# A change to a kernel

A Trainium2 kernel in Tile. Each change is traced through the code before it is run; then its result is given, and at the end why.

## The inputs

From the reference program:

~~~python
D_MODEL = 1024
BATCH = 1
SEQ = 256
DEPTH = 2
HEAD_DIM = 64
ROT_DIM = HEAD_DIM // 4
ROPE_THETA = 500000.0
NORM_EPS = 1e-6
NEG_INF = -1e30
MOBA_HEADS = 8
MOBA_BLOCK = 256
MOBA_TOPK = 3
MOBA_Q_CHUNK = 32
NSA_HEADS = 8
NSA_KV_HEADS = 2
NSA_GROUP = NSA_HEADS // NSA_KV_HEADS
NSA_CMP_LEN = 32
NSA_CMP_STRIDE = 16
NSA_CMP_HIDDEN = 256
NSA_SEL_BLOCK = 64
NSA_SEL_TOPK = 16
NSA_WINDOW = 512
NSA_Q_CHUNK = 32
NSA_FORCE = 1e4
DIFF_HEADS = 8
DIFF_QK_DIM = HEAD_DIM
DIFF_V_DIM = 2 * HEAD_DIM
DIFF_Q_CHUNK = 128
FFN_HIDDEN = -(-8 * D_MODEL // (3 * 256)) * 256
MOBA_W = MOBA_HEADS * HEAD_DIM
NSA_Q_W = NSA_HEADS * HEAD_DIM
NSA_KV_W = 3 * 2 * NSA_KV_HEADS * HEAD_DIM
NSA_GATE_W = 3 * NSA_HEADS
SPARSE_IN = 3 * MOBA_W + NSA_Q_W + NSA_KV_W + NSA_GATE_W
SPARSE_SPLITS = [MOBA_W, 2 * MOBA_W, 3 * MOBA_W, 3 * MOBA_W + NSA_Q_W, 3 * MOBA_W + NSA_Q_W + NSA_KV_W]
SPARSE_OUT = MOBA_W + NSA_Q_W
DIFF_OUT = DIFF_HEADS * DIFF_V_DIM
GRID_W = 64
CTX_LEN = 256
TOP_K = 2
def setup_inputs(seed=0):
    out = dict(first_inputs(seed))
    for name, value in second_inputs(seed + 1).items():
        if name != "x":
            out[name + "_2"] = value
    return out
def setup_inputs(seed=0):
    import zlib
    import numpy as np
    out = dict(_drawn_inputs(seed))
    spreads = {}
    factors = {'attn_norm': 3.907,
     'moba_q_norm': 8.0,
     'moba_k_norm': 8.0,
     'nsa_q_norm': 8.0,
     'nsa_k_norm': 8.0,
     'nsa_cmp_pos': 6.562,
     'diff_q_norm': 8.0,
     'diff_k_norm': 8.0,
     'diff_out_norm': 5.442,
     'ctx_2': 8.0,
     'c_ctx_2': 5.548,
     'ada_b_2': 3.6,
     'pool_scale_2': 54.38,
     'q_norm_2': 8.0,
     'q_up_2': 7.494,
     'kv_norm_2': 8.0,
     'kv_up_2': 3.055,
     'hy_conv_b_2': 8.0,
     'hy_fb1_2': 6.267,
     'hy_fb2_2': 6.974,
     'hy_fb3_2': 5.02,
     'hy_freq_2': 8.0}
    for name, (base, spread) in spreads.items():
        noise = np.random.default_rng([zlib.crc32(name.encode()), seed]).standard_normal(out[name].shape)
        drawn = base * np.exp(spread * noise) if base else spread * noise
        out[name] = __import__('jax').numpy.asarray(drawn.astype(out[name].dtype))
    for name, factor in factors.items():
        out[name] = (out[name] * factor).astype(out[name].dtype)
    return out
~~~

## The kernel

This version passes the check below. Parts that the changes do not touch are left out, as marked.

~~~python
import math
from contextlib import ExitStack
import numpy as np
import concourse.bass as bass
import concourse.tile as tile
from concourse import mybir
F32 = mybir.dt.float32
F32R = mybir.dt.float32r
BF16 = mybir.dt.bfloat16
I32 = mybir.dt.int32
AF = mybir.ActivationFunctionType
OP = mybir.AluOpType
AX = mybir.AxisListType
PSUM = bass.MemoryType.PSUM
P = 128
S = 256
D = 1024
KT = D // P
# ... lines 19 to 24 stand in the diff
SCALE = 0.125
EPS = 1e-6
LAM_INIT = 0.8 - 0.6 * float(np.exp(-0.3 * 1))
class Pack:
    def __init__(self):
        self.blocks, self.off = [], 0
    def add(self, parts):
        kc = len(parts[0][1]) // P
        n = sum(c1 - c0 for _, _, c0, c1 in parts)
# ... lines 34 to 51 left out
def pack_cols(m, k, chunks, rows=None):
    rows = rows or list(range(k))
    pk = Pack()
    for c0, c1 in chunks:
        kc = min(k // P, 2048 // (c1 - c0))
        for k0 in range(0, k // P, kc):
            kk = min(kc, k // P - k0)
            pk.add([(m, rows[k0 * P:(k0 + kk) * P], c0, c1)])
    return pk
def pack_wide(m, k, n, rows=None):
    rows = rows or list(range(k))
    pk = Pack()
    for k0 in range(0, k // P, 2):
        pk.add([(m, rows[k0 * P:(k0 + 2) * P], 0, n)])
    return pk
def pack_pair(g, u, k, f, step=256):
    pk = Pack()
    for c0 in range(0, f, step):
        for k0 in range(0, k // P, 4):
            r = list(range(k0 * P, (k0 + 4) * P))
            pk.add([(g, r, c0, c0 + step), (u, r, c0, c0 + step)])
    return pk
# ... lines 74 to 76 left out
PACKS = {
    "sp_w_in": pack_cols(0, D, SP_CHUNKS),
    "sp_w_out": pack_wide(0, D, D, SP_ROWS),
    "ffn1_gu": pack_pair(0, 1, D, FF),
    "ffn1_d": pack_wide(0, FF, D),
    "diff_w_in": pack_cols(0, D, C512(3072)),
    "diff_w_out": pack_wide(0, D, D),
    "mix_in": pack_cols(0, D, [(768, 1056), (512, 768), (0, 512)]),
    "q_up": pack_wide(0, 256, 768),
    "kv_up": pack_wide(0, 256, 1024),
    "mix_out": pack_wide(0, D, D),
# ... lines 88 to 104 left out
KINDS = ["moba_q", "moba_k", "nsa_q", "nsa_k0", "nsa_k1", "nsa_k2", "diff_q", "diff_k"]
def shape_constants():
# ... lines 107 to 121 left out
    cs = np.stack([np.cos(w), np.sin(w)]).astype(np.float32)
# ... lines 123 to 131 left out
def lay_out(inp):
# ... lines 133 to 136 left out
    half = np.arange(0, 16, 2, dtype=np.float32) / np.float32(16)
# ... lines 138 to 144 left out
    cols = {"c": col(a["c"]), "c2": col(a["c_2"]), "cctx": col(a["c_ctx_2"]), "an0": col(a["attn_norm"][0]),
# ... lines 146 to 158 left out
    f["cols"] = np.concatenate([cols[n] for n in COLS], axis=1)
    f["rope_g"] = np.broadcast_to(np.concatenate([gains[k][:16] for k in KINDS]), (P, 16 * len(KINDS)))
    f["lam"] = a["diff_lambda"].reshape(256)
    for n in ("ada_w", "ada_b", "ada_w_2", "ada_b_2"):
# ... lines 163 to 173 left out
    f["ctx"] = a["ctx_2"].reshape(S, D)
# ... lines 175 to 179 left out
    f["router"] = a["router_w_2"][0].reshape(KT, P, NE).transpose(1, 0, 2)
# ... lines 181 to 184 left out
    for n, m in src.items():
# ... lines 186 to 194 left out
    return {k: np.ascontiguousarray(v) for k, v in f.items()}
def body(ctx, tc, A, out, stop=None, start=0):
    nc = tc.nc
    V, SC, G, T = nc.vector, nc.scalar, nc.gpsimd, nc.tensor
    pool = lambda n, b, **k: ctx.enter_context(tc.tile_pool(name=n, bufs=b, **k))
    cst = pool("cst", 1)
    xp = pool("xp", 1)
    xT = pool("xT", 1)
    rawp = pool("raw", 4)
    splp = pool("spl", 3)
    adap = pool("adap", 2)
    gatep = pool("gatep", 3)
    tmp = pool("tmp", 2)
    sm = pool("sm", 2)
    psA = pool("psA", 4, space=PSUM)
    psT = pool("psT", 2, space=PSUM)
    psS = pool("psS", 2, space=PSUM)
    acc_t = lambda: psA.tile([P, 512], F32, name="acc")
    tr_t = lambda: psT.tile([P, 512], F32, name="tr")
    sc_t = lambda: psS.tile([P, 512], F32, name="sc")
    cols = cst.tile([P, NCOLS], F32, name="cols")
    nc.sync.dma_start(cols, A["cols"])
    C = lambda n: cols[:, COLO[n]:COLO[n] + COLN[n]]
    x = xp.tile([P, 2, D], F32, name="x")
    nc.sync.dma_start(x, A["x"].rearrange("(t p) d -> p t d", p=P))
    jp = cst.tile([P, P], I32, name="jp")
    G.iota(jp, pattern=[[1, P]], base=0, channel_multiplier=-1)
    ident = cst.tile([P, P], F32, name="ident")
    V.tensor_scalar(ident, jp, 0.0, None, op0=OP.is_equal)
    identb = cst.tile([P, P], BF16, name="identb")
    V.tensor_copy(identb, ident)
    maskb = cst.tile([P, P], BF16, name="maskb")
    V.tensor_scalar(maskb, jp, 0.0, NEG, op0=OP.is_gt, op1=OP.mult)
    pj = cst.tile([P, 4], I32, name="pj")
    G.iota(pj, pattern=[[-32, 4]], base=0, channel_multiplier=1)
    pjf = cst.tile([P, 4], F32, name="pjf")
    V.tensor_scalar(pjf, pj, 0.0, None, op0=OP.is_equal)
    sel4 = cst.tile([P, 32], F32, name="sel4")
    V.tensor_tensor(sel4, ident[:, 0:32], ident[:, 32:64], op=OP.add)
    V.tensor_tensor(sel4, sel4, ident[:, 64:96], op=OP.add)
    V.tensor_tensor(sel4, sel4, ident[:, 96:128], op=OP.add)
    def rsqrt(v, n):
        y = sm.tile([P, n], F32, name="rsq_y", tag=f"rsq_y{n}")
        t = sm.tile([P, n], F32, name="rsq_t", tag=f"rsq_t{n}")
        V.tensor_scalar(y.bitcast(I32), v.bitcast(I32), 1, None, op0=OP.logical_shift_right)
        V.tensor_scalar(y.bitcast(I32), y.bitcast(I32), -1, 0x5F3759DF, op0=OP.mult, op1=OP.add)
        for _ in range(3):
            V.tensor_tensor(t, y, y, op=OP.mult)
            V.tensor_tensor(t, t, v, op=OP.mult)
            V.tensor_scalar(t, t, -0.5, 1.5, op0=OP.mult, op1=OP.add)
            V.tensor_tensor(y, y, t, op=OP.mult)
        return y
    def load_split(flat, blk):
        off, kc, n, _ = blk
        w = rawp.tile([P, 2048], F32, name="raw")
        nc.sync.dma_start(w[:, :kc * n], flat[off:off + P * kc * n].rearrange("(p x) -> p x", p=P))
# ... lines 251 to 255 left out
            h = splp.tile([P, 1024], F32R, name="wh")
            SC.activation(h[:, :m], ws, AF.Copy)
            l = splp.tile([P, 1024], F32R, name="wl")
            V.tensor_tensor(l[:, :m], ws, h[:, :m].bitcast(F32), op=OP.subtract)
            for k in range(m // n):
                res.append((h[:, k * n:(k + 1) * n], l[:, k * n:(k + 1) * n]))
        return res
    def mm3(acc, xh, xl, h, l, start, stop):
        T.matmul(acc, xh, h, start=start, stop=False)
        T.matmul(acc, xl, h, start=False, stop=False)
        T.matmul(acc, xh, l, start=False, stop=stop)
    tsl = lambda t: slice(t * P, (t + 1) * P)
    def linear(xh, xl, flat, pk, b0, nk):
        n = pk.blocks[b0][2]
        accs = [acc_t() for _ in range(2)]
        k = 0
        while k < nk:
            blk = pk.blocks[b0]
            for h, l in load_split(flat, blk):
                for t in range(2):
# ... lines 276 to 281 stand in the diff
        k = 0
        for blk in pk.blocks:
            for h, l in load_split(flat, blk):
                for t in range(2):
                    for n in range(2):
# ... lines 287 to 318 stand in the diff
        for i, n in enumerate(parts):
            SC.activation(s[:, i * 8:(i + 1) * 8], C(n), AF.Silu)
            V.tensor_copy(rep[:, :, i * width:(i + 1) * width], s[:, i * 8:(i + 1) * 8, None].to_broadcast([P, 8, width]))
        return rep
    def to_T(src, scol, bcol, nk=KT, pl=None, full=None):
        xh = pl.tile([P, nk, S], F32R, name="oh") if pl else xT.tile([P, nk, S], F32R, name="xh")
        xl = pl.tile([P, nk, S], F32R, name="ol") if pl else xT.tile([P, nk, S], F32R, name="xl")
        for kp in range(nk // 2):
            tr = tr_t()
            if kp % 2 == 0:
                xn = [src(t, kp // 2) for t in range(2)]
            for t in range(2):
                for j in range(2):
                    k = (2 * kp + j) % 4
                    T.transpose(tr[:, j * S + t * P:j * S + (t + 1) * P], xn[t][:, k * P:(k + 1) * P], ident)
            if full is None:
                xm = tmp.tile([P, 2, S], F32, name="xm", tag="t2k", bufs=3)
# ... lines 336 to 341 left out
            V.tensor_tensor(xl[:, 2 * kp:2 * kp + 2], xm, xh[:, 2 * kp:2 * kp + 2].bitcast(F32), op=OP.subtract)
        return xh, xl
    def rms_T(x, ss, gain, modT, i_sh, i_sc):
        v = sm.tile([P, 2], F32, name="rv")
        V.tensor_reduce(v, ss, axis=AX.X, op=OP.add)
        V.tensor_scalar(v, v, 1.0 / D, EPS, op0=OP.mult, op1=OP.add)
        r = rsqrt(v, 2)
        scol = sm.tile([P, KT], F32, name="scol")
        V.scalar_tensor_tensor(scol, modT[:, i_sc * 8:i_sc * 8 + 8], 1.0, gain, op0=OP.add, op1=OP.mult)
        def norm(t, n):
            xt = tmp.tile([P, 512], F32, name="xn", bufs=3)
            V.tensor_scalar(xt, x[:, t, n * 512:(n + 1) * 512], r[:, t:t + 1], None, op0=OP.mult)
            return xt
        return to_T(norm, scol, modT[:, i_sh * 8:i_sh * 8 + 8])
    def sumsq(x):
        ss = sm.tile([P, 2, 2], F32, name="ss")
        for t in range(2):
            for n in range(2):
                j = tmp.tile([P, 512], BF16, name="junk")
                SC.activation(j, x[:, t, n * 512:(n + 1) * 512], AF.Square, accum_out=ss[:, t, n:n + 1])
        return ss
    def residual(accs, gate, x):
        xn = x
        ss = sm.tile([P, 2, 2], F32, name="ss")
        for t in range(2):
            for n in range(2):
                ns = slice(n * 512, (n + 1) * 512)
                y = tmp.tile([P, 512], F32, name="yg", tag="t2k", bufs=3)
                V.tensor_tensor(y, accs[t][n], gate[:, ns], op=OP.mult)
                V.tensor_tensor(xn[:, t, ns], y, x[:, t, ns], op=OP.add)
                j = tmp.tile([P, 512], BF16, name="junk")
                SC.activation(j, xn[:, t, ns], AF.Square, accum_out=ss[:, t, n:n + 1])
        return xn, ss
    def ffn(xh, xl, gu, gu_pk, dn, dn_pk, nf, fp):
        hh = fp.tile([P, nf, S], F32R, name="hh")
        hl = fp.tile([P, nf, S], F32R, name="hl")
        b = 0
        for c in range(nf // 2):
            accs, b = linear(xh, xl, gu, gu_pk, b, KT)
            hs = []
            for t in range(2):
                g = tmp.tile([P, 256], F32, name="fg")
                SC.activation(g, accs[t][:, 0:256], AF.Silu)
                h = tmp.tile([P, 256], F32, name="fh")
                V.tensor_tensor(h, g, accs[t][:, 256:512], op=OP.mult)
                hs.append(h)
            tr = tr_t()
            for t in range(2):
                for j in range(2):
                    T.transpose(tr[:, j * S + t * P:j * S + (t + 1) * P], hs[t][:, j * P:(j + 1) * P], ident)
# ... lines 392 to 396 left out
    def make_rope():
        pos = cst.tile([P, 2], I32, name="pos")
        nc.sync.dma_start(pos, A["pos"])
        inv = cst.tile([P, 8], F32, name="inv")
        nc.sync.dma_start(inv, A["inv_freq"])
        gr = cst.tile([P, len(KINDS), 16], F32, name="gr")
        nc.sync.dma_start(gr.rearrange("p k d -> p (k d)"), A["rope_g"])
        posf = sm.tile([P, 2], F32, name="posf")
        V.tensor_copy(posf, pos)
        ang = sm.tile([P, 2, 8], F32, name="ang")
        for t in range(2):
            V.tensor_scalar(ang[:, t], inv, posf[:, t:t + 1], None, op0=OP.mult)
        cs = cst.tile([P, 2, 2, 8], F32, name="cs")
        for i, shift in ((0, math.pi / 2), (1, 0.0)):
            sin_of(cs[:, i], ang, shift, [P, 2, 8])
        cos, sin = cs[:, 0], cs[:, 1]
        tab = cst.tile([P, len(KINDS), 2, 2, 16], F32, name="ropetab")
        for t in range(2):
            bc = lambda v: v[:, t, None, :].to_broadcast([P, len(KINDS), 8])
            V.tensor_tensor(tab[:, :, 0, t, 0:8], gr[:, :, 0:8], bc(cos), op=OP.mult)
            V.tensor_tensor(tab[:, :, 0, t, 8:16], gr[:, :, 8:16], bc(cos), op=OP.mult)
            V.tensor_tensor(tab[:, :, 1, t, 0:8], gr[:, :, 8:16], bc(sin), op=OP.mult)
            V.tensor_tensor(tab[:, :, 1, t, 8:16], gr[:, :, 0:8], bc(sin), op=OP.mult)
# ... lines 420 to 422 left out
    def sin_of(dst, ang, shift, shape, pl=None):
        pl = pl or sm
        two_pi = 2 * math.pi
        c1 = 6.28125
        c2 = float(np.float32(two_pi - c1).view(np.uint32) & np.uint32(0xFFFFF000)) and float(
            np.array(np.float32(two_pi - c1).view(np.uint32) & np.uint32(0xFFFFF000), np.uint32).view(np.float32))
        c3 = two_pi - c1 - c2
# ... lines 430 to 436 left out
        V.scalar_tensor_tensor(r, kf, -c2, r, op0=OP.mult, op1=OP.add)
# ... lines 438 to 443 left out
    def qk_norm_rope(views, kinds, mp, tag, order=None):
        nh = [v.shape[1] for v in views[0]]
        tot = sum(nh)
        q = mp.tile([P, 2, tot, 64], F32, name="qn" + tag, tag=f"qn{tot}")
        v = sm.tile([P, 2 * tot], F32, name="qv", tag=f"qv{tot}")
        for t in range(2):
            o = 0
            for vw, h in zip(views[t], nh):
                sq = mp.tile([P, 8, 64], F32, name="sq")
# ... lines 453 to 471 left out
        for t in range(2):
            o = 0
            for kind, h in zip(kinds, nh):
# ... lines 475 to 477 left out
                bc = lambda w: w[:, None, :].to_broadcast([P, h, w.shape[-1]])
# ... lines 479 to 485 left out
        o = mp.tile([P, npair, S], F32, name="T" + tag, tag="T" + tag)
        for a0 in range(0, npair, 2):
# ... lines 488 to 495 left out
    def softmax_pair(qT, kT, mp):
        mx = sm.tile([P, 4], F32, name="mx")
        nb = sm.tile([P, 4], F32, name="nb")
        sums = sm.tile([P, 4], F32, name="sums")
        scs, ps = [], []
        for i in range(2):
            r = slice(64 * i, 64 * i + 64)
            sc = sc_t()
            T.matmul(sc[:, 0:128], qT[r, 0:128], kT[r, 0:128], start=True, stop=False)
            T.matmul(sc[:, 128:384], qT[r, 128:256], kT[r, 0:256], start=False, stop=False)
            scs.append(sc)
        for i in range(2):
            T.matmul(scs[i][:, 0:128], identb, maskb, start=False, stop=False)
            T.matmul(scs[i][:, 256:384], identb, maskb, start=False, stop=True)
        for i in range(2):
            V.tensor_reduce(mx[:, 2 * i:2 * i + 1], scs[i][:, 0:128], axis=AX.X, op=OP.max)
            V.tensor_reduce(mx[:, 2 * i + 1:2 * i + 2], scs[i][:, 128:384], axis=AX.X, op=OP.max)
            V.tensor_scalar(nb[:, 2 * i:2 * i + 2], mx[:, 2 * i:2 * i + 2], -SCALE, None, op0=OP.mult)
            p = mp.tile([P, 384], F32, name="p", bufs=3)
            SC.activation(p[:, 0:128], scs[i][:, 0:128], AF.Exp, bias=nb[:, 2 * i:2 * i + 1], scale=SCALE,
                          accum_out=sums[:, 2 * i:2 * i + 1])
            SC.activation(p[:, 128:384], scs[i][:, 128:384], AF.Exp, bias=nb[:, 2 * i + 1:2 * i + 2], scale=SCALE,
                          accum_out=sums[:, 2 * i + 1:2 * i + 2])
            ps.append(p)
        rs = sm.tile([P, 4], F32, name="rs")
        V.reciprocal(rs, sums)
        return ps, rs
    def p_T(p, mp):
        tr = tr_t()
        for j in range(3):
            T.transpose(tr[:, tsl(j)], p[:, tsl(j)], ident)
        pT = mp.tile([P, 384], F32, name="pT", bufs=3)
        V.tensor_copy(pT, tr[:, 0:384])
        return pT
# ... lines 530 to 536 left out
    def sparse(xh, xl, mp):
        flat, pk = A["sp_w_in"], PACKS["sp_w_in"]
        accs, b = linear(xh, xl, flat, pk, 0, KT)
# ... lines 540 to 544 left out
        accs, b = linear(xh, xl, flat, pk, b, KT)
# ... lines 546 to 551 left out
        V.tensor_scalar(gts, gts, 1.0, None, op0=OP.add)
# ... lines 553 to 586 left out
                w1 = rawp.tile([P, 2048], F32, name="raw")
# ... lines 588 to 623 left out
        accs, b = linear(xh, xl, flat, pk, b, KT)
# ... lines 625 to 660 left out
        for a in range(4):
            o = acc_t()
            for br, (kT, v_of) in enumerate(((ksT, lambda k, g: vcs[:, k, 1, g * 64:(g + 1) * 64]),
                                             (kwT, lambda k, g: vw[:, k, g * 64:(g + 1) * 64]))):
                ps, rs = softmax_pair(qT[:, a], kT[:, 0], mp)
                gv = gts[:, :, 8 * (br + 1) + a:8 * (br + 2):4]
                V.tensor_tensor(rs.rearrange("p (g t) -> p g t", g=2), rs.rearrange("p (g t) -> p g t", g=2),
                                gv.rearrange("p t g -> p g t"), op=OP.mult)
                for i in range(2):
                    V.tensor_scalar(ps[i][:, 0:128], ps[i][:, 0:128], rs[:, 2 * i:2 * i + 1], None, op0=OP.mult)
                    V.tensor_scalar(ps[i][:, 128:384], ps[i][:, 128:384], rs[:, 2 * i + 1:2 * i + 2], None, op0=OP.mult)
                    pT = p_T(ps[i], mp)
                    av_T(o, i, pT, lambda k: v_of(k, i), br == 0, False)
# ... lines 674 to 679 left out
        accs, b = linear(xh, xl, flat, pk, b, KT)
        mq = qk_norm_rope([[q8(accs[t])] for t in range(2)], ["moba_q"], mp, "MQ")
        mqT = pair_T(mq, 0, 4, "moba_q", mp, "mq")
        accs, b = linear(xh, xl, flat, pk, b, KT)
        mk_ = qk_norm_rope([[q8(accs[t])] for t in range(2)], ["moba_k"], mp, "MK")
        mkT = pair_T(mk_, 0, 4, "moba_k", mp, "q")
        accs, b = linear(xh, xl, flat, pk, b, KT)
        mv = mp.tile([P, 2, 512], F32, name="mv")
        for t in range(2):
            SC.copy(mv[:, t], accs[t])
        for a in range(4):
            o = acc_t()
            ps, rs = softmax_pair(mqT[:, a], mkT[:, a], mp)
            for i in range(2):
                h = 2 * a + i
                V.tensor_scalar(ps[i][:, 0:128], ps[i][:, 0:128], rs[:, 2 * i:2 * i + 1], None, op0=OP.mult)
                V.tensor_scalar(ps[i][:, 128:384], ps[i][:, 128:384], rs[:, 2 * i + 1:2 * i + 2], None, op0=OP.mult)
                pT = p_T(ps[i], mp)
                av_T(o, i, pT, lambda k: mv[:, k, h * 64:(h + 1) * 64], True, True)
            split_out(oh, ol, 4 + a, o[:, 0:S])
        return linear_wide(oh, ol, A["sp_w_out"], PACKS["sp_w_out"], KT)
    def diff(xh, xl, mp):
        flat, pk = A["diff_w_in"], PACKS["diff_w_in"]
        lp = mp.tile([P, 4, 64], F32, name="lp")
        nc.sync.dma_start(lp.rearrange("p a d -> p (a d)"), bass.AP(tensor=A["lam"].tensor, offset=A["lam"].offset, ap=[[0, P], [1, 256]]))
        lm = mp.tile([P, 2, 64], F32, name="lm")
        V.tensor_tensor(lm, lp[:, 0:4:2], lp[:, 1:4:2], op=OP.mult)
        ls = sm.tile([P, 2], F32, name="ls")
        V.tensor_reduce(ls, lm, axis=AX.X, op=OP.add)
        SC.activation(ls, ls, AF.Exp)
        nlam = sm.tile([P, 1], F32, name="nlam")
        V.tensor_tensor(nlam, ls[:, 1:2], ls[:, 0:1], op=OP.subtract)
        V.tensor_scalar(nlam, nlam, -LAM_INIT, None, op0=OP.add)
        gcol = sm.tile([P, 1], F32, name="gcol")
        V.tensor_scalar(gcol, C("diff_o"), 1.0 - LAM_INIT, None, op0=OP.mult)
        q8 = lambda a: a.rearrange("p (h d) -> p h d", d=64)
        QT, KTt, VV = [], [], []
# ... lines 717 to 719 left out
        for half in range(2):
            for kind, store, ci in (("diff_q", QT, half), ("diff_k", KTt, 2 + half)):
                accs, _ = linear(xh, xl, flat, pk, 2 * ci, KT)
                n_ = qk_norm_rope([[q8(accs[t])] for t in range(2)], [kind], mp, "D")
                store.append(pair_T(n_, 0, 4, kind, mp, kind))
            accs, _ = linear(xh, xl, flat, pk, 2 * (4 + half), KT)
            v = mp.tile([P, 2, 512], F32, name="dv", bufs=2)
            for t in range(2):
                SC.copy(v[:, t], accs[t])
            on = [acc_t() for _ in range(2)]
            for a in range(4):
                ps, rs = softmax_pair(QT[half][:, a], KTt[half][:, a], mp)
                V.tensor_scalar(rs[:, 2:4], rs[:, 2:4], nlam, None, op0=OP.mult)
                for j, cs in ((0, slice(0, 128)), (1, slice(128, 384))):
                    V.tensor_scalar(ps[1][:, cs], ps[1][:, cs], rs[:, 2 + j:3 + j], None, op0=OP.mult)
                    V.scalar_tensor_tensor(ps[0][:, cs], ps[0][:, cs], rs[:, j:j + 1], ps[1][:, cs], op0=OP.mult, op1=OP.add)
                pT = p_T(ps[0], mp)
                vs = slice(a * P, (a + 1) * P)
                T.matmul(on[0][:, vs], pT[:, 0:128], v[:, 0, vs], start=True, stop=True)
                T.matmul(on[1][:, vs], pT[:, 128:256], v[:, 0, vs], start=True, stop=False)
                T.matmul(on[1][:, vs], pT[:, 256:384], v[:, 1, vs], start=False, stop=True)
            vv = sm.tile([P, 8], F32, name="dvv")
            for t in range(2):
                sq = mp.tile([P, 8, 64], F32, name="sq")
                SC.activation(sq.rearrange("p a b -> p (a b)"), on[t], AF.Square)
                V.tensor_reduce(vv[:, t * 4:t * 4 + 4], sq.rearrange("p (h a) b -> p h (a b)", a=2), axis=AX.X, op=OP.add)
            V.tensor_scalar(vv, vv, 1.0 / 128, EPS, op0=OP.mult, op1=OP.add)
            r = rsqrt(vv, 8)
            onn = mp.tile([P, 2, 4, P], F32, name="onn")
            for t in range(2):
                V.tensor_tensor(onn[:, t], on[t].rearrange("p (h d) -> p h d", h=4), r[:, t * 4:t * 4 + 4, None].to_broadcast([P, 4, P]), op=OP.mult)
            for a in range(0, 4, 2):
                tr = tr_t()
                for j in range(2):
                    for t in range(2):
                        T.transpose(tr[:, j * S + t * P:j * S + (t + 1) * P], onn[:, t, a + j], ident)
                k = half * 4 + a
                om = tmp.tile([P, 2, S], F32, name="xm", tag="t2k", bufs=3)
                tv = tr.rearrange("p (j s) -> p j s", j=2)
                SC.activation(oh[:, k:k + 2], tv, AF.Copy, scale=gcol)
                V.tensor_scalar(om, tv, gcol, None, op0=OP.mult)
                V.tensor_tensor(ol[:, k:k + 2], om, oh[:, k:k + 2].bitcast(F32), op=OP.subtract)
        return linear_wide(oh, ol, A["diff_w_out"], PACKS["diff_w_out"], KT)
    def store(x):
        nc.sync.dma_start(out.rearrange("(t p) d -> p t d", p=P), x)
    def plus_one(modT, i):
        s = sm.tile([P, KT], F32, name="scol")
        V.tensor_scalar(s, modT[:, i * 8:i * 8 + 8], 1.0, None, op0=OP.add)
# ... lines 768 to 770 left out
    def ln_rows(l, j):
        rows = []
        for n in ("ln_g", "ln_b"):
            t = lnp.tile([P, D], F32, name=n)
            src = A[n][l, j]
            nc.sync.dma_start(t, bass.AP(tensor=src.tensor, offset=src.offset, ap=[[0, P], [1, D]]))
            rows.append(t)
        return rows
    def ln_residual(y_of, gate, x, rows):
        st = sm.tile([P, 2, 2, 6], F32, name="bst")
        for t in range(2):
            for n in range(2):
                ns = slice(n * 512, (n + 1) * 512)
                y = tmp.tile([P, 512], F32, name="yg", tag="t2k", bufs=3)
# ... lines 785 to 787 left out
        mv = sm.tile([P, 2, 2], F32, name="bmv")
        for t in range(2):
            V.bn_aggr(mv[:, t], st[:, t])
        vv = sm.tile([P, 2], F32, name="bvv")
        V.tensor_scalar(vv, mv[:, :, 1], 1e-5, None, op0=OP.add)
        r = rsqrt(vv, 2)
        nm = sm.tile([P, 2], F32, name="bnm")
        V.tensor_tensor(nm, mv[:, :, 0], r, op=OP.mult)
        V.tensor_scalar(nm, nm, -1.0, None, op0=OP.mult)
        def norm(t, n):
            ns = slice(n * 512, (n + 1) * 512)
            z = tmp.tile([P, 512], F32, name="xn", bufs=3)
# ... lines 800 to 804 left out
    def ln_cols(l, j, modT, i_sh, i_sc):
        g, b = C(f"lg{l}{j}"), C(f"lb{l}{j}")
        sc1 = plus_one(modT, i_sc)
        bcol = sm.tile([P, KT], F32, name="bcol")
        V.tensor_tensor(bcol, sc1, b, op=OP.mult)
        V.tensor_tensor(bcol, bcol, modT[:, i_sh * 8:i_sh * 8 + 8], op=OP.add)
        V.tensor_tensor(sc1, sc1, g, op=OP.mult)
        return sc1, bcol
    def latent_T(accs, n, gain, mp, tag):
        ss = sm.tile([P, 2], F32, name="lss")
        for t in range(2):
            j = tmp.tile([P, 512], BF16, name="junk")
            SC.activation(j[:, :n], accs[t][:, :n], AF.Square, accum_out=ss[:, t:t + 1])
        V.tensor_scalar(ss, ss, 1.0 / n, EPS, op0=OP.mult, op1=OP.add)
        r = rsqrt(ss, 2)
        nk = n // P
        h = mp.tile([P, nk, S], F32R, name="lh", bufs=2)
        l = mp.tile([P, nk, S], F32R, name="ll", bufs=2)
        tr = tr_t()
        for t in range(2):
            z = tmp.tile([P, 512], F32, name="xn", bufs=3)
            V.tensor_scalar(z[:, :n], accs[t][:, :n], r[:, t:t + 1], None, op0=OP.mult)
            for k in range(nk):
                T.transpose(tr[:, k * S + t * P:k * S + (t + 1) * P], z[:, tsl(k)], ident)
        xm = tmp.tile([P, 2, S], F32, name="xm", tag="t2k", bufs=3)
        for k in range(nk):
            SC.activation(h[:, k], tr[:, k * S:(k + 1) * S], AF.Copy, scale=gain[:, k:k + 1])
            V.tensor_scalar(xm[:, k], tr[:, k * S:(k + 1) * S], gain[:, k:k + 1], None, op0=OP.mult)
        V.tensor_tensor(l, xm, h.bitcast(F32), op=OP.subtract)
        return h, l
    def axial_rope(v, t, nh, mp, ax):
        w = mp.tile([P, 2, 8, 32], F32, name="axw")
        a, b = w[:, 0, :nh], w[:, 1, :nh]
        bc = lambda c: c[:, None].to_broadcast([P, nh] + list(c.shape[1:]))
        G.tensor_tensor(a, v, bc(ax[:, t, 0]), op=OP.mult)
# ... lines 840 to 842 left out
        for x_ in range(2):
            for y in range(2):
                G.tensor_tensor(b4[:, :, x_, y], v4[:, :, x_, 1 - y], bc(s4[:, x_, y]), op=OP.mult)
        G.tensor_tensor(v, a, b, op=OP.add)
    def pool_mla(xh, xl, ch, cl, mp):
        flat, pk = A["mix_in"], PACKS["mix_in"]
        ax = mp.tile([P, 2, 2, 32], F32, name="ax")
        nc.sync.dma_start(ax, A["axial"])
        b = 0
        accs = [acc_t() for _ in range(4)]
        src = [(xh, xl, 0), (xh, xl, 1), (ch, cl, 0), (ch, cl, 1)]
        k = 0
        while k < KT:
            for h, l in load_split(flat, pk.blocks[b]):
                for acc, (sh, sl, t) in zip(accs, src):
                    mm3(acc[:, :288], sh[:, k, tsl(t)], sl[:, k, tsl(t)], h, l, k == 0, k == KT - 1)
                k += 1
            b += 1
        kr = mp.tile([P, 4, 32], F32, name="kr")
        for i in range(4):
            SC.copy(kr[:, i], accs[i][:, 256:288])
        for t in range(2):
            axial_rope(kr[:, t:t + 1], t, 1, mp, ax)
        lat = [latent_T(accs[2 * s:2 * s + 2], 256, C("kvnm"), mp, "k") for s in range(2)]
        accs, b = linear(xh, xl, flat, pk, b, KT)
        qlat = latent_T(accs, 256, C("qnm"), mp, "q")
        kT = mp.tile([P, 8, 512], F32, name="kT")
        vv = mp.tile([P, 4, 8, 64], F32, name="vv")
        kw = load_split(A["kv_up"], PACKS["kv_up"].blocks[0])
        for s in (1, 0):
            h, l = lat[s]
            accs = [[acc_t() for _ in range(2)] for _ in range(2)]
            for k in range(2):
                for t in range(2):
                    for n in range(2):
                        ns = slice(n * 512, (n + 1) * 512)
                        mm3(accs[t][n], h[:, k, tsl(t)], l[:, k, tsl(t)], kw[k][0][:, ns], kw[k][1][:, ns], k == 0, k == 1)
            for t in range(2):
                kb = (2 if s == 0 else 0) + t
                kf = mp.tile([P, 8, 96], F32, name="kf")
                G.tensor_copy(kf[:, :, 64:96], kr[:, 2 * s + t, None, :].to_broadcast([P, 8, 32]))
                for n in range(2):
                    av = accs[t][n].rearrange("p (h c d) -> p h c d", h=4, c=2)
                    SC.copy(kf[:, n * 4:(n + 1) * 4, 0:64], av[:, :, 0])
                    V.tensor_copy(vv[:, kb, n * 4:(n + 1) * 4], av[:, :, 1])
                for n in range(2):
                    tr = tr_t()
                    for j in range(4):
                        T.transpose(tr[0:96, tsl(j)], kf[:, n * 4 + j], ident)
                    (V.tensor_copy if n else SC.copy)(kT[0:96, n * 4:(n + 1) * 4, tsl(kb)],
                                                      tr[0:96].rearrange("p (h s) -> p h s", h=4))
        qw = load_split(A["q_up"], PACKS["q_up"].blocks[0])
        accs = [[acc_t() for _ in range(2)] for _ in range(2)]
        for k in range(2):
            for t in range(2):
                for n, ns in ((0, slice(0, 384)), (1, slice(384, 768))):
                    mm3(accs[t][n][:, 0:384], qlat[0][:, k, tsl(t)], qlat[1][:, k, tsl(t)], qw[k][0][:, ns], qw[k][1][:, ns], k == 0, k == 1)
        qT = mp.tile([P, 8, S], F32, name="qT")
        for t in range(2):
            qf = mp.tile([P, 8, 96], F32, name="kf")
            for n in range(2):
                SC.copy(qf[:, n * 4:(n + 1) * 4], accs[t][n][:, 0:384].rearrange("p (h d) -> p h d", h=4))
            axial_rope(qf[:, :, 64:96], t, 8, mp, ax)
            for n in range(2):
                tr = tr_t()
                for j in range(4):
                    T.transpose(tr[0:96, tsl(j)], qf[:, n * 4 + j], ident)
# ... lines 910 to 912 left out
        for hp in range(4):
            o = acc_t()
            for i in range(2):
                h = 2 * hp + i
                for t in range(2):
                    sc = sc_t()
                    T.matmul(sc, qT[0:96, h, tsl(t)], kT[0:96, h], start=True, stop=True)
                    mx = sm.tile([P, 1], F32, name="mmx")
                    V.tensor_reduce(mx, sc, axis=AX.X, op=OP.max)
                    V.tensor_scalar(mx, mx, -MSCALE, None, op0=OP.mult)
                    p = mp.tile([P, 512], F32, name="mp_p", bufs=2)
                    su = sm.tile([P, 1], F32, name="msu")
# ... lines 925 to 927 left out
                    tr = tr_t()
                    for j in range(4):
                        T.transpose(tr[:, tsl(j)], p[:, tsl(j)], ident)
                    pT = mp.tile([P, 512], F32, name="mp_pT", bufs=2)
                    (SC.copy if t else V.tensor_copy)(pT, tr)
                    for j in range(4):
                        T.matmul(o[64 * i:64 * i + 64, tsl(t)], vv[:, j, h], pT[:, tsl(j)], start=(j == 0), stop=(j == 3),
# ... lines 935 to 937 left out
        nc.sync.dma_start(band, A["band"])
        accs, b = linear(xh, xl, flat, pk, b, KT)
# ... lines 940 to 942 left out
        nc.sync.dma_start(pw, A["pool_w"].rearrange("g c d -> c g d"))
        for t in range(2):
            SC.copy(up[:, t], accs[t])
        for g in range(4):
            dT = tr_t()
            for k in range(2):
                T.matmul(dT[:, 0:S], up[:, k, tsl(g)], band[:, g, k], start=(k == 0), stop=(k == 1))
            ds_ = tmp.tile([P, 2, S], F32, name="xm", tag="t2k", bufs=3)
            V.tensor_copy(ds_[:, 0], dT[:, 0:S])
            yT = tr_t()
# ... lines 953 to 956 left out
        return linear_wide(oh, ol, A["mix_out"], PACKS["mix_out"], KT)
    def hyena_spectrum(Kd):
        with tc.tile_pool(name="filt", bufs=1) as fp:
# ... lines 960 to 970 left out
            for i in (1, 2, 3):
                ps = tr_t()
# ... lines 973 to 979 left out
            for t in range(2):
                for n in range(2):
                    ns = slice(n * 512, (n + 1) * 512)
                    hs = []
                    for d in range(2):
                        ps = acc_t()
# ... lines 986 to 993 left out
            for n in range(2):
                ns = slice(n * 512, (n + 1) * 512)
                kn = rawp.tile([P, 2, 2, 512], F32, name="kn", tag="raw")
                for i in range(2):
                    for f in range(2):
                        ps = acc_t()
# ... lines 1000 to 1003 left out
    def hyena(xh, xl, Kd, mp):
        flat, pk = A["hy_in"], PACKS["hy_in"]
# ... lines 1006 to 1030 left out
        for half in range(2):
# ... lines 1032 to 1041 left out
        for n in range(2):
# ... lines 1043 to 1045 left out
            for f in range(2):
                X = []
                for i in range(2):
                    ps = sc_t()
# ... lines 1050 to 1059 left out
        for c in range(8):
# ... lines 1061 to 1063 left out
            ps = sc_t()
            for i in range(2):
                for f in range(2):
                    T.matmul(ps[:, 0:S], Y[i][:, f, tsl(c)], idft[:, f, i], start=(i == 0 and f == 0), stop=(i == 1 and f == 1))
            y = tmp.tile([P, S], F32, name="hy", tag="fh")
            V.scalar_tensor_tensor(y, vT[:, c], C("hskip")[:, c:c + 1], ps[:, 0:S], op0=OP.mult, op1=OP.add)
# ... lines 1070 to 1072 left out
        return linear_wide(oh, ol, A["hy_out"], PACKS["hy_out"], KT)
    def route(zT, mp):
        rw = mp.tile([P, KT, NE], F32, name="rw")
        nc.sync.dma_start(rw, A["router"])
# ... lines 1077 to 1081 left out
        for t in range(2):
            ps = tr_t()
            for k in range(KT):
                T.matmul(ps[:, 0:NE], zT[:, k, tsl(t)], rw[:, k], start=(k == 0), stop=(k == KT - 1))
            lg = sm.tile([P, NE], F32, name="lg")
            V.tensor_copy(lg, ps[:, 0:NE])
            top = sm.tile([P, 8], F32, name="top")
            V.max(top, lg)
            ix = sm.tile([P, 8], mybir.dt.uint32, name="ix")
            V.max_index(ix, top, lg)
            ixf = sm.tile([P, 8], F32, name="ixf")
            V.tensor_copy(ixf, ix)
            e = sm.tile([P, 2], F32, name="re")
            nb = sm.tile([P, 1], F32, name="rnb")
            V.tensor_scalar(nb, top[:, 0:1], -1.0, None, op0=OP.mult)
            su = sm.tile([P, 1], F32, name="rsu")
# ... lines 1098 to 1100 left out
            m = sm.tile([P, NE], F32, name="rm")
# ... lines 1102 to 1105 left out
    def moe(xh, xl, zT, mp):
        comb = route(zT, mp)
        y = mp.tile([P, 2, D], F32, name="moey")
        for e in range(NE):
            accs = ffn(xh, xl, A[f"moe_gu{e}"], PACKS["moe_gu"], A[f"moe_d{e}"], PACKS["moe_d"], FE // P, mp)
            for t in range(2):
                for n in range(2):
                    ns = slice(n * 512, (n + 1) * 512)
# ... lines 1114 to 1118 left out
    dram = pool("dram", 1, space=bass.MemoryType.DRAM)
    Kd = [dram.tile([P, 2, 2, 512], F32, name=f"Kd{n}") for n in range(2)]
    hyena_spectrum(Kd)
    srep = silu_rep("srep", ["c"], 32)
    make_rope()
    gates = {}
    def new_mod(i):
        modT = cst.tile([P, 48], F32, name=f"modT{i}")
# ... lines 1127 to 1161 stand in the diff
            xh, xl = to_T(norm, *ln_cols(0, 1, modT, 0, 1))
        if l == 0:
            with tc.tile_pool(name="mla", bufs=1) as mp:
                def ctx_rows(t, n):
                    cx = tmp.tile([P, 512], F32, name="xn", bufs=3)
                    nc.sync.dma_start(cx, A["ctx"][t * P:(t + 1) * P, n * 512:(n + 1) * 512])
                    return cx
                ch, cl = to_T(ctx_rows, plus_one(ctxT, 1), ctxT[:, 0:8], pl=mp)
                accs = pool_mla(xh, xl, ch, cl, mp)
                norm = ln_residual(lambda t, n: accs[t][n], ga, x, ln_rows(l, 0))
        else:
            with tc.tile_pool(name="hyena", bufs=1) as mp:
                accs = hyena(xh, xl, Kd, mp)
                norm = ln_residual(lambda t, n: accs[t][n], ga, x, ln_rows(l, 0))
        if stop == f"m{l}":
            for t in range(2):
                for n in range(2):
                    norm(t, n)
            return store(x)
        zT = None
        if l == 1:
            zT = rawp.tile([P, KT, S], F32, name="zT", tag="raw")
# ... lines 1184 to 1190 stand in the diff
                y_of = lambda t, n: y[:, t, n * 512:(n + 1) * 512]
            norm = ln_residual(y_of, gf, x, ln_rows(l, 1))
        if stop == f"g{l}":
            for t in range(2):
                for n in range(2):
                    norm(t, n)
# ... lines 1197 to 1201 left out
def kernel(**inputs):
# ... lines 1203 to 1206 left out
    for n, v in lay_out(inputs).items():
        arrays[f"in_{n}"] = v
        aps[n] = nc.dram_tensor(f"in_{n}", v.shape, mybir.dt.from_np(v.dtype), kind="ExternalInput").ap()
    o = nc.dram_tensor("out_0_dram", (S, D), F32, kind="ExternalOutput").ap()
# ... lines 1211 to 1214 left out
    return r.results[0]["out_0_dram"].reshape(1, S, D)
~~~

## The check

Each version is built for the chip and then run in the instruction-level simulator with its race detector on. The run must end, and the outputs must be finite and agree with the reference within bounds. A version can fail by a data race, a semaphore race, a deadlock, NaN or inf, wrong values, a read of memory that it has not written, or a refusal by the build. The simulator fills memory that was never written with NaN and refuses most reads of bytes that still belong to an earlier tile. Tile gives a tile its slot at its first write; tiles of one tag take their slots in the order in which the code first writes them, while other ready work may be reordered; a deadlock over slots is found when the kernel is built.

## Change 1, to the kernel above

~~~diff
--- before.py
+++ after.py
@@ -19,6 +19,7 @@
 FF = 2816
 FE = 3584
 NE = 8
+FILL = 3
 ALPHA = (2.0 * 2) ** 0.25
 MSCALE = 96 ** -0.5
 NEG = -float(2.0 ** 100)
@@ -276,6 +277,7 @@
                     mm3(accs[t][:, :n], xh[:, k, tsl(t)], xl[:, k, tsl(t)], h, l, k == 0, k == nk - 1)
                 k += 1
             b0 += 1
+        fill(FILL)
         return accs, b0
     def linear_wide(xh, xl, flat, pk, nk):
         accs = [[acc_t() for _ in range(2)] for _ in range(2)]
@@ -287,32 +289,42 @@
                         ns = slice(n * 512, (n + 1) * 512)
                         mm3(accs[t][n], xh[:, k, tsl(t)], xl[:, k, tsl(t)], h[:, ns], l[:, ns], k == 0, k == nk - 1)
                 k += 1
+            fill(FILL)
         return accs
-    def ada_piece(w, b, r, srep, modT, gate_of, ctxT=None):
-        R = sc_t()
-        for k in range(KT):
-            for q in range(2):
+    def ada_steps(w, b, rep, modT, gates, pieces, ctxT=None, bank=None):
+        for q in pieces:
+            R = (bank or sc_t)()
+            for k in range(KT):
                 t = adap.tile([P, 1024], F32, name="adaw")
-                nc.sync.dma_start(t, w[k * P:(k + 1) * P, r * 2048 + q * 1024:r * 2048 + (q + 1) * 1024])
-                for j in range(2 * q, 2 * q + 2):
-                    T.matmul(R[32 * j:32 * j + 32], srep[:, k, :], t[:, (j - 2 * q) * 512:(j - 2 * q + 1) * 512],
+                nc.sync.dma_start(t, w[k * P:(k + 1) * P, q * D:(q + 1) * D])
+                for j in range(4):
+                    T.matmul(R[32 * j:32 * j + 32, 0:256], rep[:, k, :], t[:, j * 256:(j + 1) * 256],
                              start=(k == 0), stop=(k == KT - 1))
-        bt = tmp.tile([P, 512], F32, name="adab", tag="t2k", bufs=3)
-        nc.sync.dma_start(bt, bass.AP(tensor=b.tensor, offset=b.offset + r * 2048, ap=[[512, 4], [0, 32], [1, 512]]))
-        Rs = tmp.tile([P, 512], F32, name="adas", tag="t2k", bufs=3)
-        V.tensor_tensor(Rs, R, bt, op=OP.add)
-        tr = tr_t()
-        for c in range(4):
-            T.transpose(tr[:, c * P:(c + 1) * P], Rs[:, c * P:(c + 1) * P], ident)
-        V.tensor_copy(modT[:, r * 16:(r + 1) * 16].rearrange("p (j c) -> p c j", j=4),
-                      tr.rearrange("p (c j z) -> p c j z", c=4, j=4)[:, :, :, 0])
-        if ctxT is not None:
-            V.tensor_copy(ctxT.rearrange("p (j c) -> p c j", j=4),
-                          tr.rearrange("p (c j z) -> p c j z", c=4, j=4)[:, :, :, 16])
-        for j, (g, h) in gate_of.items():
-            bc = tr_t()
-            T.matmul(bc, pjf[:, j:j + 1].to_broadcast([P, P]), Rs, start=True, stop=True)
-            SC.copy(g[:, h * 512:(h + 1) * 512], bc)
+                yield
+            bt = tmp.tile([P, 256], F32, name="adab", tag="t2k", bufs=3)
+            nc.sync.dma_start(bt, bass.AP(tensor=b.tensor, offset=b.offset + q * D, ap=[[256, 4], [0, 32], [1, 256]]))
+            Rs = tmp.tile([P, 256], F32, name="adas", tag="t2k", bufs=3)
+            V.tensor_tensor(Rs, R[:, 0:256], bt, op=OP.add)
+            if q in gates:
+                for h in range(2):
+                    bc = tr_t()
+                    for j in range(2):
+                        T.matmul(bc[:, j * 256:(j + 1) * 256], pjf[:, 2 * h + j:2 * h + j + 1].to_broadcast([P, P]), Rs,
+                                 start=True, stop=True)
+                    SC.copy(gates[q][:, h * 512:(h + 1) * 512], bc)
+                continue
+            tr = tr_t()
+            for c in range(2):
+                T.transpose(tr[:, c * P:(c + 1) * P], Rs[:, c * P:(c + 1) * P], ident)
+            trv = tr[:, 0:256].rearrange("p (c j z) -> p c j z", c=2, j=4)
+            V.tensor_copy(modT[:, q * 8:(q + 1) * 8].rearrange("p (j c) -> p c j", j=4), trv[:, :, :, 0])
+            if ctxT is not None and q < 2:
+                V.tensor_copy(ctxT[:, q * 8:(q + 1) * 8].rearrange("p (j c) -> p c j", j=4), trv[:, :, :, 16])
+            yield
+    filler = [iter(())]
+    def fill(n):
+        for _ in range(n):
+            next(filler[0], None)
     def silu_rep(name, parts, width):
         s = cst.tile([P, 8 * len(parts)], F32, name=name + "_s")
         rep = cst.tile([P, 8, 32], F32, name=name)
@@ -1127,35 +1139,47 @@
         ga = gatep.tile([P, D], F32, name="gate")
         gf = gatep.tile([P, D], F32, name="gate")
         return modT, ga, gf
-    def ada(w, b, rep, mod, r, ctxT=None):
-        modT, ga, gf = mod
-        ada_piece(w, b, r, rep, modT, {0: {}, 1: {0: (ga, 0), 1: (ga, 1)}, 2: {2: (gf, 0), 3: (gf, 1)}}[r], ctxT)
+    def ada(i, w, b, rep, pieces, mod, ctxT=None, bank=None):
+        return ada_steps(w, b, rep, mod[0], {2: mod[1], 5: mod[2]}, pieces, ctxT, bank)
+    def drain():
+        for _ in filler[0]:
+            pass
+    srep2 = silu_rep("srep2", ["c2", "cctx"], 16)
+    ctxT = cst.tile([P, 16], F32, name="ctxT")
+    mods = [None] * 4
+    def start_mod(i, pieces=range(6), bank=None):
+        if mods[i] is None:
+            mods[i] = new_mod(i)
+        w, b = (A["ada_w"], A["ada_b"]) if i < 2 else (A["ada_w_2"], A["ada_b_2"])
+        filler[0] = ada(i, w[i % 2], b[i % 2], srep if i < 2 else srep2, pieces, mods[i], ctxT if i == 2 else None, bank)
+    if start == 0:
+        start_mod(0, (0, 1))
+    else:
+        start_mod(2)
+    drain()
     ss = sumsq(x)
     for i in range(2 if start == 0 else 0):
-        mod = new_mod(i)
-        modT, ga, gf = mod
-        for r in range(3):
-            ada(A["ada_w"][i], A["ada_b"][i], srep, mod, r)
+        modT, ga, gf = mods[i]
         xh, xl = rms_T(x, ss, C(f"an{i}"), modT, 0, 1)
         with tc.tile_pool(name=f"mix{i}", bufs=1) as mp:
+            if i == 0:
+                start_mod(0, (2, 3, 4, 5), acc_t)
             accs = (sparse if i == 0 else diff)(xh, xl, mp)
+            drain()
             x, ss = residual(accs, ga, x)
         if stop == f"a{i}":
             return store(x)
         xh, xl = rms_T(x, ss, C(f"fn{i}"), modT, 3, 4)
         with tc.tile_pool(name=f"ffn{i}", bufs=1) as fp:
+            start_mod(i + 1)
             accs = ffn(xh, xl, A[f"ffn1_gu{i}"], PACKS["ffn1_gu"], A[f"ffn1_d{i}"], PACKS["ffn1_d"], FF // P, fp)
+            drain()
             x, ss = residual(accs, gf, x)
         if stop == f"f{i}":
             return store(x)
     lnp = pool("lnp", 1)
-    srep2 = silu_rep("srep2", ["c2", "cctx"], 16)
     for l in range(2):
-        mod = new_mod(2 + l)
-        modT, ga, gf = mod
-        ctxT = sm.tile([P, 16], F32, name="ctxT")
-        for r in range(3):
-            ada(A["ada_w_2"][l], A["ada_b_2"][l], srep2, mod, r, ctxT if l == 0 and r == 0 else None)
+        modT, ga, gf = mods[2 + l]
         if l == 0:
             xh, xl = to_T(rows_of(x), plus_one(modT, 1), modT[:, 0:8])
         else:
@@ -1184,7 +1208,9 @@
         xh, xl = to_T(norm, *ln_cols(l, 0, modT, 3, 4), full=zT)
         with tc.tile_pool(name=f"ffn{2 + l}", bufs=1) as fp:
             if l == 0:
+                start_mod(3)
                 accs = ffn(xh, xl, A["ffn2_gu"], PACKS["ffn1_gu"], A["ffn2_d"], PACKS["ffn1_d"], FF // P, fp)
+                drain()
                 y_of = lambda t, n: accs[t][n]
             else:
                 y = moe(xh, xl, zT, fp)
~~~

### Trace

**Step 1. Inventory of the diff.**
- `FILL = 3`: a host constant.
- `linear` ends with `fill(FILL)`; `linear_wide` calls `fill(FILL)` after each weight block.
- `ada_piece` becomes the generator `ada_steps`. It has one PSUM tile `R` per piece of 1024 outputs, from `bank` or `sc_t`, with four matmuls of 256 columns per step. It uses tags `adaw` (2 slots), `t2k` (3 slots; `adab` and `adas` are now [128, 256]) and `tr`.
- `filler`, `fill`: host iterator state.
- `ada`, `drain`, `start_mod`, `mods`: pieces run inside the mixers and the FFNs. `srep2` and `ctxT` are made earlier, and `ctxT` moves to `cst`.
- The two layer loops take `mods[...]`. `start_mod(0, (2, 3, 4, 5), acc_t)` places `R` in tag `acc` of `psA`, which has 4 slots.
- `moe` layer: `start_mod(3)` and `drain()` around the `l == 0` FFN.

**Step 2. Arithmetic of one piece.** The DMA reads columns `q*D:(q+1)*D`, and `t[:, j*256:(j+1)*256]` goes to partitions 32j..32j+31 of `R`. The bias pattern `[[256, 4], [0, 32], [1, 256]]` at `q*D` matches it. After the transpose, output column 256j + 128c + p lands in modT column 8q + 2j + c, which is what `"p (j c) -> p c j"` names. The gate rows use `pjf[:, 2*h + j]`, one-hot at partition 32(2h+j), so halves h = 0 and 1 get column blocks 2h and 2h+1. Values agree with the old layout.

**Step 3. Do the start flags clash inside one bank?** The four `R[32*j:32*j + 32, 0:256]` groups lie in different quadrants, and the Trainium skill's PSUM page states that the bits are cleared per bank and quadrant. The two `bc` matmuls share all quadrants, but each is complete with `start=True, stop=True`, so clearing the first one's bits loses nothing.

**Step 4. Gate slots.** `gatep` has 3. First writes run ga0, gf0, ga1, gf1. The last takes ga0's slot, which was last read by the residual of mixer 0; gf0, ga1 and gf1 then fill exactly three. This closes for layer 0's FFN, and the same rotation follows later.

**Step 5. Names and moved reads.** `srep2` and `ctxT` are written before `start_mod(2)` can run. `ctxT[:, q*8:(q+1)*8]` for q = 0 and 1 writes all 16 columns before `plus_one(ctxT, 1)`. modT columns 0 to 15 of module 0 come from pieces (0, 1), drained before `rms_T`. Columns 24 to 39, read by `rms_T(..., 3, 4)`, come from pieces 3 and 4, whose writes the code issues before that read.

**Step 6. Count steps in mixer 0.** The generator has pieces 2, 3, 4, 5.
- Piece 2: steps 1 to 8 do k = 0..7. It is a gate, so `continue` skips the last yield.
- Step 9: tail of piece 2 and k = 0 of piece 3. Step 16: its k = 7. Step 17: its tail.
- Step 18: piece 4 allocates `R`, k = 0. Step 25: k = 7. Step 26: tail.
- Step 27: piece 5 allocates `R`, k = 0. Step 34: k = 7. Step 35: tail and end.

`sparse` prints six calls of `linear`. Six chunks of at most 512 also cover the 2840 input columns. So 6 × 3 = 18 steps run before `linear_wide`, and piece 4's `R` is open on entry. `pack_wide` with k = 1024 makes 4 blocks, so 12 more steps, 19 to 30, run inside `linear_wide`. `drain()` runs 31 to 35.

**Step 7. Does piece 4's `R` already block `linear_wide`?** `linear_wide` needs 4 `acc` slots and `R4` holds one. `accs[1][1]` must wait for `R4`. The remaining matmuls of `R4` need only `adaw` loads and the PE, and its tail needs `t2k` and `tr`, neither of which depends on `accs`. Later ready work may be moved ahead, so `R4` can finish and free its slot. This one closes by reordering.

**Step 8. Piece 5's `R`.** Its first write at step 27 follows, in tag `acc`, the first writes of all four `accs` at k = 0 of block 0. Those four then own all four slots of `psA`. Their only readers are in `residual(accs, ga, x)`, after `drain()`: `V.tensor_tensor(y, accs[t][n], gate[:, ns], op=OP.mult)`. So `R5` gets no slot until one such read has run.

**Step 9. Can that residual read run ahead of `R5`?** Its data are ready: `ga` comes from piece 2. Its output is `y = tmp.tile([P, 512], F32, name="yg", tag="t2k", bufs=3)`. The tail of piece 5, emitted by `drain()` before the residual, first writes `bt` and then `Rs`, both `tag="t2k"`, through `V.tensor_tensor(Rs, R[:, 0:256], bt, op=OP.add)`. Tiles of one tag are first written in code order, so every `yg` comes after `Rs`.

The cycle is then:
- `Rs` waits for the last matmul of `R5`;
- `R5` waits for a slot of `acc`;
- that slot waits for the residual's multiply;
- the multiply writes `yg`, which waits behind `Rs` in `t2k`.

Free slots in `t2k` do not help, because the order, not the count, holds `yg` back. Nor can another tile release an `acc` slot: the attention `o` tiles precede `accs`, and all four slots belong to `accs`.

**Step 10. Remaining places.** Modules 1, 2 and 3 use `sc_t`, tag `sc` in `psS`, which the FFNs' printed lines do not use. Their `Rs` therefore does not depend on `acc` slots, and the same loop does not form. In `diff` the iterator is already exhausted, so `fill` does nothing.

**Step 11. Weighing.** Values, flags and gate slots hold on the printed lines. The cycle in step 9 depends on the step count 18 + 12 = 30, at or past 27 and before 35, and on slot order only, so no schedule avoids it. The hidden lines in `sparse` could shift the count only if they called `linear` or `linear_wide`, and six calls of `linear` already cover the input. The forecast is a deadlock over slots, found when the kernel is built.

Verdict before the run: it deadlocks (chance of passing: 6 in 100).

### Result

The version deadlocked.

~~~text
DeadlockException: Deadlock detected!
Tile adaw_2336 (needed by I-2337, InstDMACopy from kernel.py::299) is waiting for a slot of tag 'adaw' (without tag= or offset=, a tile's tag is its name) of pool 'adap' (bufs=2); all of that tag's slots are held by adaw_2290, adaw_2330.
Tile acc_2289 (needed by I-2292, InstMatmult from kernel.py::301) is waiting for a slot of tag 'acc' (without tag= or offset=, a tile's tag is its name) of pool 'psA' (bufs=4); all of that tag's slots are held by acc_2133, acc_2134, acc_2135, acc_2136.
Tile wh_2531 (needed by I-2532, InstActivation from kernel.py::258) is waiting for a slot of tag 'wh' (without tag= or offset=, a tile's tag is its name) of pool 'spl' (bufs=3); all of that tag's slots are held by wh_2493, wh_2497, wh_2527.
Tile raw_2732 (needed by I-2733, InstDMACopy from kernel.py::251) is waiting for a slot of tag 'raw' (without tag= or offset=, a tile's tag is its name) of pool 'raw' (bufs=4); all of that tag's slots are held by raw_2525, raw_2595, raw_2629, raw_2698.
If the tiles on a line above must be live at the same time, raise bufs= for their tag or give some of them another tag.
  line 1237, in kernel: with tile.TileContext(nc) as tc:
~~~

## Trying a fix

Steps 8 and 9 found it: `acc_2289` is piece 5's `R`, and `acc_2133` to `acc_2136` are the `accs` of `linear_wide`. `adaw_2290` and `adaw_2330` are its first two loads. The repair tried here first-writes that `R` before those four.

~~~diff
--- before.py
+++ after.py
@@ -710,4 +710,5 @@
                 av_T(o, i, pT, lambda k: mv[:, k, h * 64:(h + 1) * 64], True, True)
             split_out(oh, ol, 4 + a, o[:, 0:S])
+        drain()
         return linear_wide(oh, ol, A["sp_w_out"], PACKS["sp_w_out"], KT)
     def diff(xh, xl, mp):
~~~

Steps 19 to 35 now come before `linear_wide`, so the last two `R` tiles are written, read and released without waiting for `residual`; the four `accs` then follow. The eighteen steps inside the `linear` calls stay spread, and the later `drain()` finds an exhausted iterator. The risk is a second fault behind the first, in modules 1 to 3, whose `R` uses `sc` inside the FFNs; there the gate slots rotate through three and no cycle shows on the printed lines. Chance of passing: 85 in 100.

The patched version passed the check.

The pass confirms that the cycle is gone and that none follows in modules 1 to 3; the patched version was not run on a chip. The patch cures the fault by first-writing piece 5's `R` before the four `accs`. It gives up placing steps 19 to 30 between the weight blocks of that `linear_wide`, whose `fill(FILL)` now finds nothing. The FFN calls keep theirs. The printed lines show no other place to mend.

## Why change 1 failed

The rule is the one the check states: tiles of one tag are first written in the order in which the code writes them. Free slots cannot help a tile that stands behind another in that order. The message shows the `acc` slots held by the four `accs` but names no `t2k` tile; the link through `t2k` follows from this rule and the printed order of `bt`, `Rs` and `yg`.

Before the change, modulation ran ahead of the mixer with `R` from `sc_t`, so no `R` was open beside the `accs` of `linear_wide`.

On a chip. The build stops while the instructions are being ordered, so no program exists and nothing reaches a chip.

The trace in hindsight. The forecast was right. Steps 8 and 9 decided it, with the count of step 6.

False words: step 1, "`moe` layer", for an `l == 0` branch that calls `ffn`. Step 5, "`srep2` and `ctxT` are written before `start_mod(2)` can run": `ctxT` is only created there, and pieces 0 and 1 of module 2 write it. Step 11, "at or past 27 and before 35": it suffices that 18 is below 27, since a later `drain()` would open piece 5's `R` after the `accs` anyway.

The failing run settles step 7: all four `accs` got slots, so piece 4's `R` was freed. Step 11's left-out lines shifted no count. The patched version's pass bears out step 10 for the FFNs and step 2's values.

To carry over. When background work takes a slot of a tag inside another computation, check whether that tag's holders are released only by code emitted after the background work's tail, and whether the releasing instruction must wait for that tail, because it reads what the tail writes or because, as here, it first-writes a tile of a second tag that the tail also uses: first writes within a tag keep code order.
